# A change to a kernel

A Trainium2 kernel in raw Bass. Each change is traced through the code before it is run; then its result is given, and at the end why.

## The inputs

From the reference program:

~~~python
D_MODEL = 1024
BATCH = 1
SEQ = 1024
DEPTH = 1
D_CONV = 512
CONV_K = 3
N_HEADS = 8
HEAD_DIM = 64
D_ATTN = N_HEADS * HEAD_DIM
N_IDX_HEADS = 8
IDX_DIM = 64
TOPK_MAX = 256
Q_BLOCK = 128
N_BUCKETS = 32
MAX_EXACT = 16
MAX_DISTANCE = 128
D_FF = -(-8 * D_MODEL // (3 * 256)) * 256
EPS = 1e-6
PROJ_SIZES = (
    D_CONV, D_CONV, D_CONV,
    D_ATTN, HEAD_DIM, HEAD_DIM,
    N_IDX_HEADS * IDX_DIM, IDX_DIM,
    N_IDX_HEADS,
    D_MODEL, D_MODEL,
)
N_PROJ = int(sum(PROJ_SIZES))
PROJ_SPLITS = [int(v) for v in np.cumsum(PROJ_SIZES)[:-1]]
DEPTH_2 = 2
N_A = DEPTH_2 // 2
N_B = DEPTH_2 - N_A
EXPAND = 2
A_WIDTH = EXPAND * D_MODEL
POOL_WINDOWS = (2, 4, 8, 16)
N_POOL_GROUPS = len(POOL_WINDOWS)
GROUP_WIDTH = A_WIDTH // N_POOL_GROUPS
N_HEADS_2 = D_MODEL // HEAD_DIM
N_KV_HEADS = max(1, N_HEADS_2 // 8)
GQA_GROUPS = N_HEADS_2 // N_KV_HEADS
B_WIDTH = N_HEADS_2 * HEAD_DIM
WINDOW = 128
BLOCK = 128
NEG_INF = -1e30
_drawn_inputs = setup_inputs
def setup_inputs(seed=0):
    out = dict(first_inputs(seed))
    for name, value in second_inputs(seed + 1).items():
        if name != "x":
            out[name + "_2"] = value
    return out
def setup_inputs(seed=0):
    import zlib
    import numpy as np
    out = dict(_drawn_inputs(seed))
    spreads = {}
    factors = {'b_gate': 8.0,
     'g_ffn': 4.18,
     'g_final': 2.687,
     'norm_g_2': 4.14,
     'ada_b_2': 3.817,
     'a_scale_2': 3.036,
     'kv_norm_g_2': 8.0,
     'kv_ada_b_2': 8.0,
     'b_sinks_2': 37.023,
     'rel_bias_2': 3.197}
    for name, (base, spread) in spreads.items():
        noise = np.random.default_rng([zlib.crc32(name.encode()), seed]).standard_normal(out[name].shape)
        drawn = base * np.exp(spread * noise) if base else spread * noise
        out[name] = __import__('jax').numpy.asarray(drawn.astype(out[name].dtype))
    for name, factor in factors.items():
        out[name] = (out[name] * factor).astype(out[name].dtype)
    return out
~~~

## The kernel

This version passes the check below. Parts that the changes do not touch are left out, as marked.

~~~python
from contextlib import ExitStack
import numpy as np
import concourse.bass as bass
from concourse import mybir
F32 = mybir.dt.float32
FR = mybir.dt.float32r
ALU = mybir.AluOpType
ACT = mybir.ActivationFunctionType
AXX = mybir.AxisListType.X
S = 1024
NT = 8
T = 4096
# ... lines 13 to 28 left out
    def up(self, *events):
        self.n += self.step
        for event in events:
            self.table[event] = (self.name, self.n)
        return self.sem
class Ins:
    def then_inc(self, sem, n):
        return self
# ... lines 37 to 39 left out
    def wait_ge(self, signal, n):
        if signal is not None and self.passed.get(signal.name, 0) < n:
            self.e.wait_ge(signal.sem, n)
            self.passed[signal.name] = n
    def matmul(self, *a, **k):
        return self.e.matmul(*a, **k) if self.e else Ins()
    def transpose(self, *a, **k):
        return self.e.transpose(*a, **k) if self.e else Ins()
    def activation(self, *a, **k):
        return self.e.activation(*a, **k) if self.e else Ins()
    def tensor_tensor(self, *a, **k):
        return self.e.tensor_tensor(*a, **k) if self.e else Ins()
# ... lines 52 to 59 left out
    def memset(self, *a, **k):
        return self.e.memset(*a, **k) if self.e else Ins()
# ... lines 62 to 73 left out
def pipeline(n, stages):
    for s in range(min(lag for lag, _ in stages), n + max(lag for lag, _ in stages)):
        for lag, f in stages:
            if 0 <= s - lag < n:
                f(s - lag)
class Half:
    def __init__(self, ap):
        self.ap, self.before, self.taken = ap, [], 0
class Blocks:
    def __init__(self, name, hi, lo, f32):
        self.name, self.hi, self.lo, self.f32 = name, hi, lo, f32
# ... lines 85 to 91 left out
class Net:
# ... lines 93 to 97 left out
        self.sig = {}
        self.units = self.n_blocks = 0
    def tell(self, name, sem, step=1):
        self.sig[name] = Signal(self.table, name, sem, step)
        return self.sig[name]
    def at(self, *event):
        if self.dry:
            return None, 0
        name, n = self.table[event]
        return self.sig[name], n
    def sb(self, name, tile, cols=S, dt=F32, off=0, parts=128):
        key = (name, tile, dt)
        if key not in self.mem:
# ... lines 111 to 118 left out
    def setup(self):
# ... lines 120 to 127 left out
            self.mem["ps"] = [self.nc.alloc_psum_tensor(f"ps{i}", [128, S], F32) for i in range(4)]
        self.halves = [Half(t[:, h * 512:h * 512 + 512]) for t in self.mem["ps"] for h in (0, 1)]
        self.pool4, self.takes = [0, 1, 2, 3], 0
# ... lines 131 to 138 left out
        self.vec = small("vec", V_ALL)
# ... lines 140 to 159 left out
        self.ah = [m(f"ah{j}", j, FR) for j in range(NT)]
        self.al = [m(f"al{j}", 8 + j, FR) for j in range(NT)]
        self.qh = [m(f"qh{j}", 16 + j, FR) for j in range(4)]
        self.ql = [m(f"ql{j}", 20 + j, FR) for j in range(4)]
        self.KH, self.KL = m("kp0", 24, FR), m("kp2", 26, FR)
        self.kt, self.kt2 = m("kt", 33), m("kt2", 34)
        off = [0]
        for b in range(NT):
            off.append(off[-1] + (b + 1) * 128)
        smt = m("sm", 28, cols=off[-1])
# ... lines 170 to 176 stand in the diff
        self.ch = [m(f"ch{j}", 32 + j, FR) for j in range(4)]
        self.cl = [m(f"cl{j}", j, FR) for j in range(4)]
        self.oh = [m(f"oh{j}", 4 + j, FR) for j in range(4)]
        self.ol = [m(f"ol{j}", 12 + j, FR) for j in range(4)]
        self.X = [m(f"X{j}", 8 + j) for j in range(NT)]
        self.XO = [m(f"XO{j}", j) for j in range(NT)]
        self.B2 = self.seven("B2", {"B11": 8, "B21": 12, "T3": 16, "T2": 20, "T4": 24, "B22": 28, "T1": 32})
        self.B3 = self.seven("B3", {"B11": 16, "B21": 20, "T1": 24, "T3": 28, "T2": 32, "B22": 0, "T4": 4})
        self.mh = [m(f"mh{j}", 16 + j, FR) for j in range(8)]
        self.ml = [m(f"ml{j}", 24 + j, FR) for j in range(8)]
        self.bh = [m(f"bh{j}", 16 + j, FR) for j in range(NT)]
        self.bl = [m(f"bl{j}", 24 + j, FR) for j in range(NT)]
        self.bh2 = [m(f"bh2{j}", i, FR) for j, i in enumerate((4, 5, 6, 7, 0, 1, 16, 17))]
        self.bl2 = [m(f"bl2{j}", i, FR) for j, i in enumerate((32, 33, 34, 35, 2, 3, 18, 19))]
        gtile = [32, 33, 34, 35, 0, 1, 2, 3, 4, 5, 6, 7]
        self.G = [(m(f"gh{i}", 32 + i, FR), m(f"gl{i}", 2 + i, FR)) for i in range(4)]
        place = lambda i, d: (m(f"gp{i}", i, FR), m(f"gq{i}", i + d, FR))
# ... lines 194 to 225 left out
        self.hd = self.dram("hd", [22 * 128, S])
# ... lines 227 to 256 left out
    def take(self, e, key, wide=True, ring=None):
        self.takes += 1
        if ring is not None:
            place = [ring.pop(0)]
            ring.extend(place)
        elif wide:
            i = min(self.pool4, key=lambda i: max(h.taken for h in self.halves[2 * i:2 * i + 2]))
            place = self.halves[2 * i:2 * i + 2]
        else:
            place = [min((self.halves[2 * i + h] for i in self.pool4 for h in (0, 1)), key=lambda x: x.taken)]
        for half in place:
            for before in half.before:
                e.wait_ge(*self.at("free", before))
            half.before, half.taken = [key], self.takes
        self.places[key] = place[0].ap if len(place) == 1 else self.mem["ps"][i][:, :]
        return self.places[key]
    def ps(self, key):
        return self.places[key]
# ... lines 275 to 277 left out
        self.po, self.kept = self.halves[2 * i:2 * i + 2], i
# ... lines 279 to 295 left out
    def add_raw(self, name, tile, after=()):
        self.raws.append([(name, self.sb(f"raw{name}", tile)), tuple(after)])
    def add_slot(self, tile, after=()):
# ... lines 299 to 347 left out
        at = {kind: b0 + i for i, kind in enumerate(kinds)}
# ... lines 349 to 372 left out
    def sp_w(self, e, key, ahead=4):
# ... lines 374 to 382 left out
    def act_w(self, e, key, ahead=6):
        while self.n_act < self.upto(key, ahead):
# ... lines 385 to 390 left out
            e.activation(self.block_hi(b)[:, 0:n], src, ACT.Copy).then_inc(self.sig["whi"].up(("bhi", b)), 1)
            self.n_act += 1
    def block_sums(self, e, b, signal):
        kind, u, c, n, pair = self.blocks[b]
        u, v, at = pair
        r0, r1 = self.raw_of[u][1], self.raw_of[v][1]
        low, high = slice(0, 512), slice(512, 1024)
        for event in self.slot_free[b]:
# ... lines 399 to 407 left out
        e.tensor_tensor(self.block_sum(b), x, y, ALU.add).then_inc(signal.up(("wsum", b)), 1)
# ... lines 409 to 419 left out
        end, at = self.upto(key, ahead), self.made_by[who]
# ... lines 421 to 438 left out
    def pool_w(self, e, key, ahead=6):
        self.low_w(e, "pool", key, ahead, self.sig["wlo"])
    def dve_w(self, e, key, ahead=6):
        self.low_w(e, "dve", key, ahead, self.sig["vwlo"])
    def gemm(self, e, key, u, acts, halves=(0, 1), col0=0, m=128, hooks={}, end=True, wide=True):
# ... lines 444 to 446 left out
        for k in range(nk):
# ... lines 448 to 451 left out
            hi, lo, ready = acts[k]
# ... lines 453 to 472 left out
        for before in half.before:
            e.wait_ge(*self.at("free", before))
        self.takes += 1
        half.before, half.taken = [key], self.takes
        self.places[key] = self.mem["ps"][i][:, :]
        return self.places[key]
    def gemm2(self, e, keys, us, acts, h, m=(128, 128), hooks={}):
        outs = [self.take_half(e, key, i, h) for i, key in enumerate(keys)]
        c = slice(h * 512, h * 512 + 512)
        for k in range(NT):
            hi, lo, ready = acts[k]
# ... lines 484 to 501 left out
    def prods(self, e, o, L, R, first, last):
        for i, (a, b) in enumerate(((L[0], R[0]), (L[0], R[1]), (L[1], R[0]))):
            ins = e.matmul(o, a, b, start=first and i == 0, stop=last and i == 2)
        return ins
    def by_norm(self, nm, hi, lo, p=(0, 0)):
# ... lines 507 to 510 left out
    SEVEN = {"P1": ("A11", "B11", "a"), "Q5": ("s1", "T1", "d"), "Q6": ("s2", "T2", "b"), "Q7": ("s3", "T3", "c"),
             "P2": ("A12", "B21", "a"), "P3": ("s4", "B22", "d"), "Q4": ("A22", "T4", "c")}
    ONTO = {"P2": "p1", "P3": "V", "Q4": "c22"}
    def pe_block(self, e, key, name, b, B):
        block, bank = self.SEVEN[name][1:]
# ... lines 516 to 531 left out
    def pe_pair(self, e, key, w0, w1, B, hooks={}):
        u, at = self.pair(key, w0, w1)
# ... lines 534 to 552 left out
        for event in free:
            e.wait_ge(*self.at(*event))
        e.activation(to, self.ps((key, "a")), ACT.Copy).then_inc(self.sig["evac"].up(("p1", key)), 1)
    def dve_uv(self, e, key, o):
        vec, U, V = self.sig["vec"], o[:, 0:512], o[:, 512:1024]
# ... lines 558 to 563 left out
    def dve_c22(self, e, key, o):
        V = o[:, 512:1024]
# ... lines 566 to 568 left out
    def dve_c12(self, e, key, o, to, free=()):
        e.wait_ge(*self.at("U", key))
        e.wait_ge(*self.at("prod", key, "P3"))
        for event in free:
# ... lines 573 to 575 left out
    def dve_c21(self, e, key, o):
        U = o[:, 0:512]
# ... lines 578 to 608 left out
        marks = [("acc", nm.name, a, h, j), ("sqfree", nm.name, i)]
# ... lines 610 to 620 left out
    def pe_sums(self, e, nm, h, ring=None):
# ... lines 622 to 634 left out
        vec = self.sig["vec"]
# ... lines 636 to 648 left out
        marks = [("rstd", nm.name, h)] + ([] if diagonal else [("free", ("sums", nm.name, h))])
# ... lines 650 to 689 left out
    def dve_steps(self, e, nm, p, h, g, lo, hi, shift=None, after=(), turned=False, tiles=None):
# ... lines 691 to 729 left out
    def act_steps(self, e, nm, p, h, hi, shift=None, after=(), tiles=None):
# ... lines 731 to 746 left out
    def pool_scaled(self, e, nm, p, h, lo, hi, hooks={}, tiles=range(NT)):
# ... lines 748 to 755 left out
    def act_square2(self, e, nm, j, h, event, first=()):
        c, i = slice(h * 512, h * 512 + 512), 8 * h + j
        e.wait_ge(*self.at(*event))
        for before in first if i < 4 else [("prod", "sq", nm.name, (i - 4) // 8, (i - 4) % 8)]:
# ... lines 760 to 775 left out
        vec, r = self.sig["vec"], self.r8s(nm, h)
# ... lines 777 to 805 left out
        for event in events:
# ... lines 807 to 811 left out
    def dve_scale(self, e, nm, j, h, g, before=()):
# ... lines 813 to 815 left out
        for event in before:
            e.wait_ge(*self.at(*event))
        marks = [("scaled", nm.name, h, j)]
# ... lines 819 to 824 left out
    def block_low(self, e, B, block, i, src, shift=None):
        e.wait_ge(*self.at("sethi", B.name, block, i))
        done = self.sig["vlo"].up(("setlo", B.name, block, i))
        hi = B.hi[block][i].bitcast(F32)
# ... lines 829 to 851 left out
    def dve_set1(self, e, nm, B, g, after, hooks={}, shift=None):
        vec = self.sig["vec"]
# ... lines 854 to 856 left out
        for event in after:
# ... lines 858 to 897 left out
    def act_set1(self, e, nm, B, after, hooks={}, shift=None):
        x1 = [nm.X[j][:, 512:1024] for j in range(NT)]
        for event in after:
# ... lines 901 to 945 left out
        e.tensor_tensor(o, o, self.quot[:, :], ALU.mult).then_inc(self.sig["vec"].up((event + "q", key)), 1)
# ... lines 947 to 955 left out
        A, C, sig = self.A, self.C, self.sig
# ... lines 957 to 1025 left out
    def act_start(self, e):
# ... lines 1027 to 1037 left out
        turned = lambda *tile: lambda: self.act_turned(e, *tile)
# ... lines 1039 to 1056 left out
        vec, nm = self.sig["vec"], self.n1
# ... lines 1058 to 1085 left out
        e.tensor_copy(self.vec[:, :], self.ps("vec")[:, 0:V_ALL]).then_inc(vec.up(("vec",), ("free", "vec")), 1)
        square(4)
        e.wait_ge(*self.at("vec"))
        self.dve_scaled(e, nm, 0, 0, self.v(V_GMIX), self.al, self.ah, turned=True, hooks={
            1: lambda: square(6), 3: lambda: square(7), 4: lambda: mean(1), 5: lambda: rest(1)})
        self.dve_scaled(e, nm, 1, 1, self.v(V_GMIX), self.al, self.ah, turned=True)
    def pool_scaled1(self, e):
        self.pool_scaled(e, self.n1, 0, 0, self.al, self.ah)
    def pe_first_two(self, e, keys, w8s, hi, lo, nm, p, m=(128, 128), hooks=None, turns=False, rstd=True):
# ... lines 1095 to 1106 left out
    def pe_index(self, e):
        W = self.A["w_in"][0]
        turned = lambda *tiles: lambda: self.pe_rest(e, *tiles)
# ... lines 1110 to 1142 left out
        for event in self.norm1_over():
# ... lines 1144 to 1154 left out
        for event in after:
# ... lines 1156 to 1158 left out
    def k_lo(self, e, i, signal):
        e.wait_ge(*self.at("khi", i))
        e.tensor_tensor(self.KL[:, :], self.kt2[:, :], self.KH[:, :].bitcast(F32), ALU.subtract).then_inc(
            signal.up(("klo", i)), 1)
    def act_index(self, e):
        self.act_w(e, self.IK, 4)
        self.act_w(e, self.IQ0, 4)
        for event in self.norm1_over():
            e.wait_ge(*self.at(*event))
        e.wait_ge(*self.at("prod", "ik"))
        e.activation(self.kt[0:72, :], self.ps("ik")[0:72, :], ACT.Copy).then_inc(
            self.sig["evac"].up(("kt0",), ("free", "ik")), 1)
        for j in range(4):
# ... lines 1172 to 1175 left out
            e.activation(self.qh[j][:, :], self.ps(("iq", j))[:, :], ACT.Copy).then_inc(
# ... lines 1177 to 1181 left out
        for event in self.norm1_over():
# ... lines 1183 to 1195 left out
    def dve_q_lo(self, e, j):
        e.wait_ge(*self.at("iqh", j))
        e.wait_ge(*self.at("xd", 4 + j))
        e.scalar_tensor_tensor(out=self.ql[j][:, :], in0=self.ps(("iq", j))[:, :], scalar=1.0,
                               in1=self.qh[j][:, :].bitcast(F32), op0=ALU.mult, op1=ALU.subtract).then_inc(
# ... lines 1201 to 1213 left out
        ps = [self.take(e, key, W > 512) for key in keys]
# ... lines 1215 to 1220 left out
    def act_scores(self, e):
        for b in range(2, NT):
            W = (b + 1) * 128
            for hd in range(8):
                i = (b - 2) * 8 + hd
                e.wait_ge(*self.at("prod", ("score", b, hd)))
                if i >= 5:
                    e.wait_ge(*self.at("tfree", i - 5))
                e.activation(self.tmp[i % 5][:, 0:W], self.ps(("score", b, hd))[:, 0:W], ACT.Relu).then_inc(
                    self.sig["evac"].up(("relu", b, hd), ("free", ("score", b, hd))), 1)
    def dve_scores(self, e):
        vec = self.sig["vec"]
        for b in range(2, NT):
            W = (b + 1) * 128
            for hd in range(8):
# ... lines 1236 to 1238 left out
                e.wait_ge(*self.at("relu", b, hd))
# ... lines 1240 to 1242 left out
                else:
                    e.wait_ge(*self.at("sm", b, hd - 1))
                    e.scalar_tensor_tensor(out=self.SM[b], in0=r[:, 0:W], scalar=w, in1=self.SM[b], op0=ALU.mult,
                                           op1=ALU.add).then_inc(vec.up(("tfree", i), ("sm", b, hd)), 1)
# ... lines 1247 to 1261 left out
    def pool_scores(self, e):
        gps = self.sig["gps"]
        for event in self.norm1_over():
            e.wait_ge(*self.at(*event))
        for b in range(2, NT):
            e.wait_ge(*self.at("sm", b, 7))
            d = self.SM[b][:, b * 128:b * 128 + 128]
            e.affine_select(out=d, in_=d, compare_op=ALU.is_ge, fill=FUT, base=0, pattern=[[-1, 128]],
                            channel_multiplier=1).then_inc(gps.up(("future", b)), 1)
# ... lines 1271 to 1277 left out
    def sp_conv(self, e):
        for j in range(4):
            for name in ("cc", "cx", "cb"):
                self.sp_w(e, (name, j))
            e.wait_ge(*self.at("conv", j))
# ... lines 1283 to 1285 left out
    def act_copy(self, e, key, i, func=ACT.Copy, **k):
# ... lines 1287 to 1295 left out
    def pool_conv(self, e):
        gps = self.sig["gps"]
        for j in range(4):
# ... lines 1299 to 1305 left out
            e.tensor_tensor(x1[:, :], x1[:, :], x2[:, :], ALU.mult).then_inc(gps.up(("u", j)), 1)
            e.wait_ge(*self.at("u", j))
            e.wait_ge(*self.at("tfree", i + 2 - 5))
            e.tensor_scalar(y[:, :], x1[:, :], w[2], None, ALU.mult).then_inc(gps.up(("y", j, 0)), 1)
            for sh in (1, 2):
                e.wait_ge(*self.at("y", j, sh - 1))
                e.tensor_scalar(x2[:, 0:S - sh], x1[:, 0:S - sh], w[2 - sh], None, ALU.mult).then_inc(
# ... lines 1313 to 1315 left out
                e.tensor_tensor(y[:, sh:S], y[:, sh:S], x2[:, 0:S - sh], ALU.add).then_inc(gps.up(*marks), 1)
# ... lines 1317 to 1319 left out
            e.tensor_tensor(y[:, :], y[:, :], x3[:, :], ALU.mult).then_inc(gps.up(("conv", j), ("tfree", i + 3)), 1)
# ... lines 1321 to 1353 left out
    def act_flip(self, e, name, T):
        for i in range(2):
            e.wait_ge(*self.at("prod", (name, i)))
            e.activation(T[:, i * 1024:i * 1024 + 1024], self.ps((name, i)), ACT.Copy).then_inc(
# ... lines 1358 to 1375 left out
    def act_qkv(self, e):
# ... lines 1377 to 1380 left out
        e.activation(self.kt[:, :], self.ps("kv"), ACT.Copy).then_inc(self.sig["evac"].up(("kt1",), ("free", "kv")), 1)
        self.act_k_hi(e, 1, [("prod", self.INDEXED)])
        for j in range(3):
# ... lines 1384 to 1388 left out
            e.activation(self.qh[j][:, :], self.tmp[i % 5][:, :], ACT.Copy).then_inc(self.sig["ahi"].up(("qhi", j)), 1)
            if j == 1:
                self.act_flip(e, "t1", self.T1)
    def dve_qkv(self, e):
        for hd in range(8):
            t = self.T1[:, hd * 256:hd * 256 + 256]
            e.wait_ge(*self.at("flipped", "t1", hd // 4))
            e.tensor_scalar(t, t, self.T1[:, hd * 256:hd * 256 + 1], 8.0, ALU.subtract, ALU.mult).then_inc(
                self.sig["vec"].up(("t1", hd)), 1)
    def pool_qkv(self, e):
        self.pool_w(e, "kv")
        self.k_lo(e, 1, self.sig["plo"])
        for j in range(4):
            self.pool_w(e, ("q", j), 4 if j == 3 else 6)
            if j < 3:
                i = self.QT + j
                e.wait_ge(*self.at("qhi", j))
                e.tensor_tensor(self.ql[j][:, :], self.tmp[i % 5][:, :], self.qh[j][:, :].bitcast(F32),
                                ALU.subtract).then_inc(self.sig["plo"].up(("qlo", j), ("tfree", i)), 1)
    ITEMS1 = [(b, hd) for b in range(NT) for hd in range(8)]
    PROJECTED = ("prod", ("q", 3))
    EARLY = 6
    def half_projected(self):
        return ("bused", self.first[self.unit_no[("q", 3)]])
    def pe_values_pads(self, e, key, src, src_event):
        p = self.take(e, key)
        e.wait_ge(*self.at(*src_event))
# ... lines 1416 to 1442 stand in the diff
            b, hd = self.ITEMS1[n]
            if n % 2 or (late and n < self.EARLY):
                return
            for event in (("qhi", hd // 2), ("qlo", hd // 2), *self.KEYS1):
                e.wait_ge(*self.at(*event))
            c, qh, ql = slice(b * 128, b * 128 + 128), self.qh[hd // 2], self.ql[hd // 2]
            for part, (s0, s1) in enumerate(self.parts1(b)):
                ps = [self.take(e, ("s", n + k, part), ring=self.p_score) for k in (0, 1)]
                for i, (q, k) in enumerate(((qh, self.KH), (qh, self.KL), (ql, self.KH))):
                    for p, r in zip(ps, (slice(0, 64), slice(64, 128))):
                        ins = e.matmul(p[:, 0:s1 - s0], q[r, c], k[r, s0:s1], start=i == 0, stop=i == 2)
                ins.then_inc(self.sig["prod"].up(*(("prod", ("s", n + k, part)) for k in (0, 1))), 1)
        def turn(n):
            b, hd = self.ITEMS1[n]
            L = self.LA[n % 7]
            e.wait_ge(*self.at("soft", n))
            for part, i0, i1 in self.turns1(b):
                p = self.take(e, ("p", n, part), ring=self.p_turn)
                for i in range(i0, i1):
                    ins = e.transpose(p[:, (i - i0) * 128:(i - i0) * 128 + 128], L[:, i * 128:i * 128 + 128],
                                      self.ident[:, :])
                marks = [("prod", ("p", n, part))]
                if i1 == b + 1:
                    marks += [("lfree", n)] + [("tfree", self.AT + 59 + i) for i in range(5) if self.last_of(i) == n]
# ... lines 1467 to 1489 stand in the diff
        score(0, False)
        score(2, False)
        u = self.unit(("q", 3), self.w8(self.A["w_in"][0], C_Q + 128 * 3))
        self.gemm(e, ("q", 3), u, self.by_norm(self.n1, self.ah, self.al, (0, 1)), hooks={5: lambda: score(4, False)})
        pipeline(64, [(0, score), (4, turn), (6, lambda n: values(n, 1)), (5, lambda n: values(n, 0))])
    KEYS1 = (("klo", 1),)
    def parts1(self, b):
        W = (b + 1) * 128
        cut = min(512, W - 256)
# ... lines 1499 to 1506 stand in the diff
        def norm(n, late=True):
            if n % 2 and not (late and n < 4):
                W, L = (self.ITEMS1[n][0] + 1) * 128, self.LA[n % 7]
                e.wait_ge(*self.at("share", n))
# ... lines 1511 to 1528 stand in the diff
            W, L = (self.ITEMS1[n][0] + 1) * 128, self.LA[n % 7]
            mf, mx, sm, rs = self.st1(n)
            e.wait_ge(*self.at("top", n))
            e.activation(L[:, 0:W], L[:, 0:W], ACT.Exp, bias=mx, scale=-1.0, accum_out=sm).then_inc(
                self.sig["evac"].up(("exp", n)), 1)
        def conv(n):
            if n < 63:
                return
            e.wait_ge(*self.at("top", 63))
            for j in range(4):
                e.wait_ge(*self.at("chl", j))
                e.activation(self.ch[j][:, :], self.tmp[(self.CH + j) % 5][:, :], ACT.Copy).then_inc(
                    self.sig["ahi"].up(("chi", j)), 1)
        self.act_w(e, ("q", 3), 4)
        for n in range(4):
# ... lines 1544 to 1562 stand in the diff
    def dve_attend(self, e):
        vec = self.sig["vec"]
        def norm(n, late=True):
            if late and n < self.EARLY:
                return
            mf, mx, sm, rs = self.st1(n)
            e.wait_ge(*self.at("exp", n))
            e.reciprocal(rs, sm).then_inc(vec.up(("share", n)), 1)
        def top_far(n):
            b = self.ITEMS1[n][0]
            (s0, s1), L = self.parts1(b)[0], self.LA[n % 7]
            if b > 1:
# ... lines 1575 to 1578 left out
                e.tensor_tensor_reduce(L[:, 0:s1], self.ps(("s", n, 0))[:, 0:s1], self.SM[b][:, 0:s1], -0.125, 3.0e38,
                                       ALU.add, ALU.min, self.st1(n)[0]).then_inc(
                    vec.up(("far", n), ("free", ("s", n, 0))), 1)
        def top_near(n, late=True):
            if late and n < self.EARLY:
                return
            b, hd = self.ITEMS1[n]
            parts, L = self.parts1(b), self.LA[n % 7]
# ... lines 1587 to 1590 left out
            if b > 1:
                e.wait_ge(*self.at("near", n))
                e.wait_ge(*self.at("far", n))
                near = L[:, s0:s1]
            else:
# ... lines 1596 to 1599 left out
                    e.wait_ge(*self.at("lfree", n - 7))
                near = self.T1[:, hd * 256 + 256 - s1:hd * 256 + 256]
            e.tensor_tensor_reduce(L[:, s0:s1], self.ps(key)[:, 0:s1 - s0], near, -0.125, mf if b > 1 else 3.0e38,
                                   ALU.add, ALU.min, mx).then_inc(vec.up(("top", n), ("free", key)), 1)
        def turned(n):
            for part, PH, PL, src in self.turned1(n):
                e.wait_ge(*self.at("ph", n, part))
# ... lines 1607 to 1618 stand in the diff
            norm(n, False)
        e.wait_ge(*self.at("qhi", 3))
# ... lines 1621 to 1627 stand in the diff
        e.affine_select(out=t1, in_=t1, compare_op=ALU.is_ge, fill=NEG, base=0, pattern=[[0, 8], [-1, 128]],
                        channel_multiplier=1).then_inc(self.sig["gps"].up(("t1c",)), 1)
        def near(n):
            b, hd = self.ITEMS1[n]
            if b < 2:
                return
            W, L, s0 = (b + 1) * 128, self.LA[n % 7], self.parts1(b)[1][0]
# ... lines 1635 to 1637 left out
            if s0 < W - 256:
                e.tensor_scalar(L[:, s0:W - 256], self.SM[b][:, s0:W - 256], 1.0, None, ALU.mult)
            e.tensor_tensor(L[:, W - 256:W], self.T1[:, hd * 256:hd * 256 + 256], self.SM[b][:, W - 256:W],
                            ALU.add).then_inc(self.sig["gps"].up(("near", n)), 1)
        def norm(n, late=True):
            if n % 2 == 0 and not (late and n < self.EARLY):
                W, L = (self.ITEMS1[n][0] + 1) * 128, self.LA[n % 7]
                e.wait_ge(*self.at("share", n))
                e.tensor_scalar(L[:, 0:W], L[:, 0:W], self.st1(n)[3], None, ALU.mult).then_inc(
# ... lines 1647 to 1658 stand in the diff
            for side in (0, 1):
                for j in (j0, j0 + 1):
                    yield side, j, i
                    i += 1
    def pe_branch(self, e):
        a = self.made(self.ch, self.cl, [[("chi", j), ("clo", j)] for j in range(4)])
        b = self.made(self.oh, self.ol, [[("ohi", j), ("olo", j)] for j in range(4)])
        for j0 in range(0, 8, 2):
            for side, acts in ((0, a), (1, b)):
                w = self.A[("w_branch_a", "w_branch_b")[side]][0]
                u = self.unit(("branch", side, j0), self.w8(w, 128 * j0, 256, nk=4))
                for j in (j0, j0 + 1):
                    self.gemm(e, ("br", side, j), u, acts, col0=128 * (j - j0), end=j > j0)
# ... lines 1672 to 1690 left out
    def act_branch(self, e):
        for event in self.ATTENDED:
            e.wait_ge(*self.at(*event))
        for j in range(4):
            e.activation(self.oh[j][:, :], self.OT[:, j * S:j * S + S], ACT.Copy).then_inc(
                self.sig["ahi"].up(("ohi", j)), 1)
        for j0 in range(0, 8, 2):
            for side in (0, 1):
                self.act_w(e, ("branch", side, j0))
                if side:
                    for j in (j0, j0 + 1):
                        e.wait_ge(*self.at("merged", j))
                        e.activation(self.mh[j][:, :], self.merged(j), ACT.Copy).then_inc(
# ... lines 1704 to 1706 left out
    def conv_lo(self, e, j, signal):
        e.wait_ge(*self.at("chi", j))
        e.tensor_tensor(self.cl[j][:, :], self.tmp[(self.CH + j) % 5][:, :], self.ch[j][:, :].bitcast(F32),
                        ALU.subtract).then_inc(signal.up(("clo", j), ("tfree", self.CH + j)), 1)
    def dve_branch(self, e):
        vec = self.sig["vec"]
        e.wait_ge(*self.at("pv", 31))
        for j in range(2):
            self.conv_lo(e, j, self.sig["vlo"])
        for j in range(4):
            e.wait_ge(*self.at("ohi", j))
            e.tensor_tensor(self.ol[j][:, :], self.OT[:, j * S:j * S + S], self.oh[j][:, :].bitcast(F32),
                            ALU.subtract).then_inc(self.sig["vlo"].up(("olo", j)), 1)
        for side, j, i in self.branch_order():
# ... lines 1721 to 1725 left out
            if side:
                e.wait_ge(*self.at("gated", 1, j))
                e.tensor_tensor(self.merged(j), self.merged(j), s[:, :], ALU.add).then_inc(
                    vec.up(("merged", j), ("tfree", i)), 1)
    def pool_branch(self, e):
        for event in self.ATTENDED:
# ... lines 1732 to 1734 left out
        for j0 in range(0, 8, 2):
            for side in (0, 1):
                self.pool_w(e, ("branch", side, j0))
                if side:
                    for j in (j0, j0 + 1):
                        i = self.BR + 4 * (j // 2) + j % 2
                        e.wait_ge(*self.at("mhi", j))
                        e.tensor_tensor(self.ml[j][:, :], self.merged(j), self.mh[j][:, :].bitcast(F32),
                                        ALU.subtract).then_inc(self.sig["plo"].up(("mlo", j), ("tfree", i)), 1)
# ... lines 1744 to 1764 left out
    def dve_update(self, e, nm, name, h, j, before, gate=None, squares=True):
# ... lines 1766 to 1768 left out
        for event in before:
            e.wait_ge(*self.at(*event))
        marks = ("sum", nm.name, h, j), ("free", (name, h, j))
        if gate is None:
            e.tensor_tensor(X[:, c], X[:, c], p, ALU.add).then_inc(self.sig["vec"].up(*marks), 1)
        else:
            e.scalar_tensor_tensor(out=X[:, c], in0=p, scalar=gate(j), in1=X[:, c], op0=ALU.mult,
                                   op1=ALU.add).then_inc(self.sig["vec"].up(*marks), 1)
        if not nm.two and squares:
            self.dve_square(e, nm, j, h)
    def pe_out(self, e):
        acts = self.made(self.mh, self.ml, [[("mhi", j), ("mlo", j)] for j in range(NT)])
        W = self.A["w_out"][0]
# ... lines 1782 to 1812 left out
        for event in self.branch_over():
# ... lines 1814 to 1846 left out
    def pe_down(self, e, name, g, W, rows, tiles, places, hooks={}):
# ... lines 1848 to 1856 left out
    def pe_ffn(self, e):
        A, B = self.A, self.B2
# ... lines 1859 to 1889 left out
    def sp_ffn(self, e):
        self.sp_w(e, (("ff", 0), "begin"), 4)
        for f in range(self.NF):
# ... lines 1893 to 1910 left out
            e.dma_start(self.hd[f * 128:f * 128 + 128, :], self.hidden_place(f)[1][:, :]).then_inc(
# ... lines 1912 to 1923 left out
        for event in self.down_free(f):
# ... lines 1925 to 1937 left out
    def act_ffn(self, e):
        B = self.B2
# ... lines 1940 to 2004 left out
        B, vec = self.B2, self.sig["vec"]
# ... lines 2006 to 2110 left out
        for event in [("adasum", c - 2)] if c >= 2 else self.set_done(self.B2):
# ... lines 2112 to 2114 left out
    def dve_ada(self, e, steps):
        vec = self.sig["vec"]
        for c in steps:
            acc = self.ada_acc[c // 8 % 2]
            w, row = self.ada[c % 2], self.cact[:, c % 8:c % 8 + 1]
# ... lines 2120 to 2137 left out
    def pe_join(self, e):
        tiles = self.group(5)
        acts = self.made(*zip(*(self.GP[f] for f in tiles)), [[("ghi", "down", f), ("glo", "down", f)] for f in tiles])
        W = self.A["w_ffn_down"][0]
# ... lines 2142 to 2183 left out
    def pe_pool(self, e):
        A, B = self.A, self.B3
# ... lines 2186 to 2209 left out
    def pe_group(self, e, g):
        W = self.A["a_w_group_2"][0, g]
        us = [self.unit(("y", 4 * g + k), self.w8(W, 128 * k, 256, nk=4)) for k in (0, 2)]
        out = {}
        for part in ((0, 1, 2), (3,)) if g == 3 else ((0, 1, 2, 3),):
            for m in range(4):
                if part[0] == 0:
                    out[m] = self.take(e, ("y", 4 * g + m))
                for k in part:
# ... lines 2219 to 2222 left out
                    hi, lo = self.PO[k]
# ... lines 2224 to 2278 left out
    def act_pool(self, e):
        B, evac, ahi = self.B3, self.sig["evac"], self.sig["ahi"]
# ... lines 2281 to 2332 left out
        key = ("uz", t)
        e.wait_ge(*self.at("prod", key, "P2"))
        for event in self.u_free(t):
# ... lines 2336 to 2363 left out
        B, vec = self.B3, self.sig["vec"]
# ... lines 2365 to 2440 left out
        vec, g, w = self.sig["vec"], t // 4, 2 << t // 4
# ... lines 2442 to 2444 left out
        for event in [("prod", ("y", 4 * g - 1))] if g else self.set_done(self.B3):
# ... lines 2446 to 2460 left out
    def dve_pooled(self, e, t):
        H, L = self.PO[t % 4]
# ... lines 2463 to 2479 left out
    def pe_keys(self, e):
        acts = self.made(*zip(*(self.GA[t] for t in range(12, 16))),
                         [[("ghi", "pool", t), ("glo", "pool", t)] for t in range(12, 16)])
        W = self.A["a_w_out_2"][0]
# ... lines 2484 to 2559 left out
        for part, (tile, row) in enumerate(zip(self.qb[j % 2], (j, 16 + j))):
# ... lines 2561 to 2572 left out
        for event in self.POOL_TMP:
# ... lines 2574 to 2668 left out
    def dve_keys(self, e):
        for event in self.POOL_TMP:
            e.wait_ge(*self.at(*event))
        n4 = self.n4
        update = lambda h, j, squares=True: self.dve_update(e, n4, "pl", h, j, [("px", j, 2)], self.md(16), squares=squares)
# ... lines 2674 to 2699 left out
        e.tensor_scalar(self.nsk[:, :], self.sk[:, :], -1.0, None, ALU.mult).then_inc(self.sig["vec"].up(("nsk",)), 1)
        for j in range(8):
            hi, lo = (i for i, _, _ in self.b_tiles(j))
# ... lines 2703 to 2716 left out
        for event in self.POOL_TMP:
# ... lines 2718 to 2762 left out
        ps = [self.take(e, ("s2", n, odd), ring=self.p_score) for odd in (0, 1)]
        for event in (("q2hi", j), ("q2lo", j), ("k2lo", j // 4)):
# ... lines 2765 to 2773 left out
    def pe_window(self, e):
# ... lines 2775 to 2779 left out
        def turned(n):
            if n:
                turn(n)
        def turn(n):
            L = self.tmp[n % 4]
# ... lines 2785 to 2791 left out
        def values(n):
# ... lines 2793 to 2798 left out
            for odd in (0, 1):
                e.wait_ge(*self.at("p2lo", n, odd))
                for blk, c0, c1, p0 in ((2 * m, 0, 256, 128), (2 * m + 1, 128, 256, 384), (2 * m - 1, 0, 128, 0)):
                    if blk < 0:
                        continue
                    V, pc = [self.v2(j // 4, low, blk, odd) for low in (0, 1)], slice(odd * 512 + p0, odd * 512 + p0 + c1 - c0)
# ... lines 2805 to 2809 left out
        self.p_turn, self.p_out = h[0:3], h[3:4]
# ... lines 2811 to 2829 left out
    def act_exps2(self, e, n):
        L = self.tmp[n % 4]
        mm, sm, es, rd = self.st2(n)
        for odd, i, k, o in self.each2(n):
# ... lines 2834 to 2839 left out
    def act_window(self, e):
        def exps(n):
            if n >= 2:
                self.act_exps2(e, n)
        def turned(n):
# ... lines 2845 to 2849 left out
        def stored(n):
# ... lines 2851 to 2857 left out
    def dve_window(self, e):
        vec = self.sig["vec"]
        def top(n):
            j, m = self.ITEMS2[n]
            L, mm = self.tmp[n % 4], self.st2(n)[0]
# ... lines 2863 to 2877 left out
        def norm(n):
# ... lines 2879 to 2881 left out
        def turned_low(n):
            PH, PL = self.pt2[n % 2]
# ... lines 2884 to 2888 left out
        def stored(n):
# ... lines 2890 to 2895 left out
    def pool_window(self, e):
        def norm(n):
# ... lines 2898 to 2912 left out
            e.tensor_tensor(sm, sm, es, ALU.add).then_inc(self.sig["gps"].up(("all2", n)), 1)
# ... lines 2914 to 2925 left out
    def pe_final(self, e):
        self.pe_turn_out_wait = None
        acts = [(self.o2h[j], self.o2l[j], [[("z2hi", 2 * j + 1), ("z2lo", 2 * j + 1)]] * 2) for j in range(NT)]
        W = self.A["b_w_out_2"][0]
# ... lines 2930 to 2944 left out
        for event in self.WINDOWED:
# ... lines 2946 to 2961 left out
    def act_final(self, e):
        for event in self.WINDOWED:
            e.wait_ge(*self.at(*event))
        def row(i):
# ... lines 2966 to 2989 left out
    def dve_final(self, e):
        for event in self.WINDOWED:
            e.wait_ge(*self.at(*event))
        row = lambda i: lambda: self.dve_row(e, i)
# ... lines 2994 to 3101 left out
    for part in (count.pe, count.sp, count.act, count.dve, count.pool):
# ... lines 3103 to 3155 left out
~~~

## The check

Each version is built for the chip and then run in the instruction-level simulator with its race detector on. The run must end, and the outputs must be finite and agree with the reference within bounds. A version can fail by a data race, a semaphore race, a deadlock, NaN or inf, wrong values, a read of memory that it has not written, or a refusal by the build. The simulator fills memory that was never written with NaN and refuses most reads of bytes that still belong to an earlier tile.

## Change 1, to the kernel above

~~~diff
--- before.py
+++ after.py
@@ -170,7 +170,8 @@
         self.SM = [smt[:, off[b]:off[b + 1]] for b in range(NT)]
         self.T1 = m("t1", 34, cols=2048)
         self.LA = [self.tmp[(self.AT + i) % 5] for i in range(5)] + [m("la5", 25), m("la6", 27)]
-        self.VE, self.VO, self.VLE, self.VLO = (m(f"vp{i}", i, FR) for i in range(4))
+        self.VS = m("vs", 0, FR)
+        self.OS = [m(f"os1{i}", 3, F32, 256, 1024 * i) for i in range(2)]
         self.pt1 = [(m(f"pth{i}", (4, 12)[i], FR, cols=2048), m(f"ptl{i}", (6, 14)[i], FR, cols=2048))
                     for i in range(2)]
         self.OT = m("ot", 8, cols=4096)
@@ -1416,27 +1417,21 @@
         for i in range(NT):
             ins = e.transpose(p[:, i * 128:i * 128 + 128], src[:, i * 128:i * 128 + 128], self.ident[:, :])
         ins.then_inc(self.sig["prod"].up(("prod", key)), 1)
-    def value_pads(self, key, pads, row):
+    def value_parts(self, key, row):
         v = self.ps(key)[:, :].rearrange("p (i c) -> p i c", c=128)[:, :, row:row + 64]
-        for n, (H, L, c) in enumerate(((pads[0], pads[1], 0), (pads[2], pads[3], 64))):
-            yield n, v, *(x[:, :].rearrange("p (i c) -> p i c", c=128)[:, :, c:c + 64] for x in (H, L))
-    def act_value_pads(self, e, key, pads, row, after):
+        VS = self.VS[:, :].rearrange("p (i c) -> p i c", c=128)
+        return v, VS[:, :, 0:64], VS[:, :, 64:128]
+    def act_values(self, e, key, row, after):
+        v, hi, lo = self.value_parts(key, row)
         e.wait_ge(*self.at("prod", key))
         for event in after:
             e.wait_ge(*self.at(*event))
-        for n, v, h, l in self.value_pads(key, pads, row):
-            e.activation(h, v, ACT.Copy).then_inc(self.sig["ahi"].up(("vhi", key, n)), 1)
-    def dve_value_pads(self, e, key, pads, row):
-        for n, v, h, l in self.value_pads(key, pads, row):
-            e.wait_ge(*self.at("vhi", key, 1))
-            marks = [("vlo", key, n)] + ([("free", key)] if n else [])
-            e.tensor_tensor(l, v, h.bitcast(F32), ALU.subtract).then_inc(self.sig["vlo"].up(*marks), 1)
-    def pool_zero_v(self, e, pads, event, after):
-        for x in after:
-            e.wait_ge(*self.at(*x))
-        for p, h in pads:
-            ins = e.memset(p[:, :].rearrange("p (i c) -> p i c", c=128)[:, :, h:h + 64].bitcast(F32), 0.0)
-        ins.then_inc(self.sig["gps"].up(event), 1)
+        e.activation(hi, v, ACT.Copy).then_inc(self.sig["ahi"].up(("vhi", key)), 1)
+    def dve_values(self, e, key, row):
+        v, hi, lo = self.value_parts(key, row)
+        e.wait_ge(*self.at("vhi", key))
+        e.tensor_tensor(lo, v, hi.bitcast(F32), ALU.subtract).then_inc(
+            self.sig["vlo"].up(("vlo", key), ("free", key)), 1)
     def pe_attend(self, e):
         self.pe_values_pads(e, "v1", self.kt, ("kt1",))
         def score(n, late=True):
@@ -1467,23 +1462,22 @@
                 ins.then_inc(self.sig["prod"].up(*marks), 1)
         def values(n, part):
             b, hd = self.ITEMS1[n]
-            if n % 4 < 2:
+            if n % 2 == 0:
                 return
-            odd = hd % 2
-            if not odd and part == 0:
-                self.take(e, ("o", n // 4), ring=self.p_out)
-            po = self.ps(("o", n // 4))
-            V = (self.VO, self.VLO) if odd else (self.VE, self.VLE)
-            PH, PL = self.pt1[odd]
-            for event in (("zv1",), ("vlo", "v1", 1), ("pl", n - 2), ("pl", n)):
+            p = n // 2
+            if part == 0:
+                self.take(e, ("o", p), ring=self.p_out)
+            po = self.ps(("o", p))[:, 0:256]
+            PH, PL = self.pt1[p % 2]
+            for event in (("vlo", "v1"), ("pl", n - 1), ("pl", n)):
                 e.wait_ge(*self.at(*event))
             mid = (b + 2) // 2
             for i in (range(mid, b + 1) if part else range(mid)):
-                c, c2 = slice(i * 128, i * 128 + 128), slice(i * 256, i * 256 + 256)
-                ins = self.prods(e, po[:, 0:256], (V[0][:, c], V[1][:, c]), (PH[:, c2], PL[:, c2]),
-                                 odd == 0 and i == 0, odd == 1 and i == b)
+                V, c2 = self.VS[:, i * 128:i * 128 + 128], slice(i * 256, i * 256 + 256)
+                e.matmul(po, V, PH[:, c2], start=i == 0, stop=False)
+                ins = e.matmul(po, V, PL[:, c2], start=False, stop=i == b)
                 if i == b:
-                    ins.then_inc(self.sig["prod"].up(("pv", self.pv(n))), 1)
+                    ins.then_inc(self.sig["prod"].up(("pv", p)), 1)
         tiles = sorted(self.pool4, key=lambda i: max(x.taken for x in self.halves[2 * i:2 * i + 2]))
         h = [self.halves[2 * i + k] for i in tiles for k in (0, 1)]
         self.p_score, self.p_turn, self.p_out = h[2:6], h[6:8] + h[0:1], h[1:2]
@@ -1499,8 +1493,6 @@
         return [(0, cut), (cut, W)] if cut > 0 else [(0, W)]
     def turns1(self, b):
         return [(0, 0, 4), (1, 4, b + 1)] if b > 3 else [(0, 0, b + 1)]
-    def pv(self, n):
-        return n // 4 * 2 + n % 2
     def last_of(self, i):
         return max(n for n in range(64) if n % 7 == (59 + i) % 5)
     def act_attend(self, e):
@@ -1511,18 +1503,16 @@
                 e.activation(L[:, 0:W], L[:, 0:W], ACT.Copy, scale=self.st1(n)[3]).then_inc(
                     self.sig["evac"].up(("soft", n)), 1)
         def turned(n):
-            e.wait_ge(*(self.at("pv", self.pv(n - 4)) if n >= 4 else self.at(*self.PROJECTED)))
+            e.wait_ge(*(self.at("pv", n // 2 - 2) if n >= 4 else self.at(*self.PROJECTED)))
             for part, PH, PL, src in self.turned1(n):
                 e.wait_ge(*self.at("prod", ("p", n, part)))
                 e.activation(PH, src, ACT.Copy).then_inc(self.sig["ahi"].up(("ph", n, part)), 1)
         def stored(n):
-            b, hd = self.ITEMS1[n]
-            if n % 4 == 3:
-                j0 = hd // 4 * 2
-                o = self.OT[:, :].rearrange("p (j t) -> p j t", j=4)[:, j0:j0 + 2, b * 128:b * 128 + 128]
-                e.wait_ge(*self.at("pv", self.pv(n)))
-                e.activation(o, self.ps(("o", n // 4))[:, 0:256].rearrange("p (j t) -> p j t", j=2), ACT.Copy).then_inc(
-                    self.sig["evac"].up(("ot", n // 4), ("free", ("o", n // 4))), 1)
+            if n % 2:
+                p = n // 2
+                e.wait_ge(*self.at("pv", p))
+                e.activation(self.OS[p % 2][:, :], self.ps(("o", p))[:, 0:256], ACT.Copy).then_inc(
+                    self.sig["evac"].up(("ocopy", p)), 1)
         def exps(n, late=True):
             if late and n < self.EARLY:
                 return
@@ -1544,19 +1534,19 @@
             exps(n, False)
             if n > 1:
                 norm(2 * n - 3, False)
-        self.act_value_pads(e, "v1", (self.VE, self.VLE, self.VO, self.VLO), 64, [self.half_projected()])
+        self.act_values(e, "v1", 64, [self.half_projected()])
         exps(4, False)
         exps(5, False)
         self.act_w(e, ("q", 3))
         e.wait_ge(*self.at(*self.PROJECTED))
         e.wait_ge(*self.at("prod", self.INDEXED))
         e.activation(self.qh[3][:, :], self.ps(("q", 3))[:, :], ACT.Copy).then_inc(self.sig["ahi"].up(("qhi", 3)), 1)
-        pipeline(64, [(4, turned), (2, norm), (7, stored), (0, exps), (4, conv)])
+        pipeline(64, [(7, stored), (4, turned), (2, norm), (0, exps), (4, conv)])
     def st1(self, n):
         return [self.st[:, (n % 8) * 8 + i:(n % 8) * 8 + i + 1] for i in range(4)]
     def turned1(self, n):
         b, hd = self.ITEMS1[n]
-        PH, PL = (p[:, :].rearrange("p (i h c) -> p i h c", h=2, c=128)[:, :, n // 2 % 2, :] for p in self.pt1[n % 2])
+        PH, PL = (p[:, :].rearrange("p (i h c) -> p i h c", h=2, c=128)[:, :, n % 2, :] for p in self.pt1[n // 2 % 2])
         for part, i0, i1 in self.turns1(b):
             src = self.ps(("p", n, part))[:, 0:(i1 - i0) * 128].rearrange("p (i c) -> p i c", c=128)
             yield part, PH[:, i0:i1, :], PL[:, i0:i1, :], src
@@ -1607,12 +1597,21 @@
                 marks = [("free", ("p", n, part))] + ([("pl", n)] if part == len(self.turns1(self.ITEMS1[n][0])) - 1 else [])
                 e.scalar_tensor_tensor(out=PL, in0=src, scalar=1.0, in1=PH.bitcast(F32), op0=ALU.mult,
                                        op1=ALU.subtract).then_inc(self.sig["vlo"].up(*marks), 1)
+        def folded(n):
+            if n % 2:
+                (b, hd), p = self.ITEMS1[n], n // 2
+                o = self.OT[:, hd // 2 * S + b * 128:hd // 2 * S + b * 128 + 128]
+                po, s = self.ps(("o", p)), self.OS[p % 2]
+                e.wait_ge(*self.at("ocopy", p))
+                e.tensor_tensor(o[0:64, :], po[64:128, 0:128], s[0:64, 0:128], ALU.add)
+                e.tensor_tensor(o[64:128, :], po[0:64, 128:256], s[64:128, 128:256], ALU.add).then_inc(
+                    vec.up(("ot", p), ("free", ("o", p))), 1)
         for n in range(4):
             top_near(n, False)
             if n:
                 norm(n - 1, False)
         norm(3, False)
-        self.dve_value_pads(e, "v1", (self.VE, self.VLE, self.VO, self.VLO), 64)
+        self.dve_values(e, "v1", 64)
         for n in (4, 5):
             top_near(n, False)
         for n in (4, 5):
@@ -1621,7 +1620,7 @@
         e.scalar_tensor_tensor(out=self.ql[3][:, :], in0=self.ps(("q", 3))[:, :], scalar=1.0,
                                in1=self.qh[3][:, :].bitcast(F32), op0=ALU.mult, op1=ALU.subtract).then_inc(
             self.sig["vlo"].up(("qlo", 3), ("free", ("q", 3))), 1)
-        pipeline(64, [(0, top_far), (2, norm), (0, top_near), (4, turned)])
+        pipeline(64, [(7, folded), (0, top_far), (2, norm), (0, top_near), (4, turned)])
     def pool_attend(self, e):
         t1 = self.T1[:, :].rearrange("p (h c) -> p h c", h=8)[:, :, 128:256]
         e.wait_ge(*self.at("t1", 7))
@@ -1647,12 +1646,10 @@
                     self.sig["gps"].up(("soft", n)), 1)
         norm(0, False)
         norm(2, False)
-        self.pool_zero_v(e, ((self.VE, 64), (self.VLE, 64), (self.VO, 0), (self.VLO, 0)), ("zv1",),
-                         [self.half_projected()])
         norm(4, False)
         self.pool_w(e, ("q", 3))
         pipeline(64, [(-2, near), (2, norm)])
-    ATTENDED = (("pv", 31), ("ot", 15), ("pl", 63))
+    ATTENDED = (("pv", 31), ("ot", 31), ("pl", 63))
     def branch_order(self):
         i = self.BR
         for j0 in range(0, 8, 2):
~~~

### Trace

1. The diff, in order.
- Setup: `VE, VO, VLE, VLO` (tiles 0 to 3) become `VS` (tile 0, FR) and two `OS` tiles of 256 F32 in tile 3, offsets 0 and 1024.
- Pad helpers and `pool_zero_v` go; `value_parts`, `act_values` and `dve_values` pack hi in columns 0:64 and lo in 64:128 of each block.
- `values` in `pe_attend` runs for every odd `n`, with `p = n // 2`; two matmuls per block into one bank.
- `pv()` goes. ACT: `turned` waits on `n // 2 - 2`; `stored` copies to `OS`, event `ocopy`, and moves first in the pipeline.
- `turned1`: buffer by pair, slot by `n % 2`.
- DVE: new `folded` at lag 7, events `ot` and `free o` on `vec`.
- Pool: zeroing and its wait removed. `ATTENDED` takes `("ot", 31)`.

2. Arithmetic of the pack. A matmul gives `lhsT.T @ rhs`, so `po` rows 0:64 hold Vhi·P and rows 64:128 hold Vlo·P, with P summed over `PH` and `PL`. Columns 0:128 belong to the even head (`n % 2 == 0`) and 128:256 to the odd one, since `turned1` writes slot `n % 2` of each 256-column block and `c2 = slice(i * 256, i * 256 + 256)` reads both. `folded` forms `po[64:128, 0:128] + s[0:64, 0:128]`: low plus high for the even head, into rows 0:64. The second forms high from `po[0:64, 128:256]` plus low from `s[64:128, 128:256]`, into rows 64:128. The column `hd // 2 * S + b * 128` equals the old `j0`/`j0 + 1` layout, with parity choosing the row half. The values agree; lo·lo is an added small term.

3. Start flags. For b=0, `mid = 1`: part 0 runs i=0, where PH has start and PL has stop and increments `pv`; part 1 has an empty range and never touches `ins`. For b=7, `mid = 4`: part 0 runs 0..3, part 1 runs 4..7 and increments at i=7. Is a second group open in that bank? `p_out` is `h[1:2]`, one bank, outside `p_score` and `p_turn`, and each group ends before the next take. The start flag clears only this bank.

4. Operand rules for `folded`. Each instruction has one PSUM input and one SBUF input. The Trainium skill's Vector page allows one PSUM tensor input, and its refusal for differing start partitions compares SBUF inputs only; `po` at 64 beside `s` at 0 is one SBUF input. The hang model also needs two SBUF inputs. Starts are 0 and 64 for 64 partitions, F32 out to SBUF. `VS` hi is written by an ACT copy and lo by a subtract, both to FR, as the removed pads were.

5. Is every byte of `VS` written before use? `(i c)` with c=128 gives eight blocks; hi fills 0:64, lo 64:128, all eight. PE waits `("vlo", "v1")`, and the DVE write follows `("vhi", key)`. The missing `zv1` has no byte left to protect.

6. Tile 0 held `ah[0]`. `act_values` keeps `self.half_projected()`, the same guard the old tile-0 pad had. Pool lost that wait; its following lines, `norm(4)`, `pool_w` and the pipeline, write `LA` and weight lows, with `share` printed in `norm`, and none of them depends on tiles 0 to 3.

7. Tile 3. `OS` is first written in `stored(1)` after `pv 0`, which PE issues after the whole q3 gemm, so `ah[3]` is finished. Each copy is 1024 bytes; two at 0 and 1024 fit in the 4096-byte tile if the offset counts bytes. The body of `sb` and the definition of `m` are left out, so neither that unit nor the positional order is shown; 256 × 4 matches bytes. At the end `cl[3]` reuses tile 3: `dve_branch` makes only j=0,1 (tiles 0 and 1) after `pv 31`, and Pool, the other maker, first waits `ATTENDED`, now including `ot 31`, the last read of `OS`.

8. Can ACT overwrite `OS[p % 2]` before `folded` of p−2 read it? `stored` waits only `pv p`. PE began group p after `take` waited `free ("o", p-1)`, incremented by the second add for p−1, which follows the p−2 adds on DVE, a strict FIFO engine. The event chain DVE, PE, ACT orders it.

9. The first add in `folded` carries no increment. Its successor's increment releases both `ot` and `free`. DVE is strict FIFO, and the skill says the next op ordinarily does not start until the pipe drains; a held second instruction starts only when earlier ones finished. Here the output moves from quadrant 0 to quadrant 2, so it is held. The earlier add is complete when the later increments.

10. `pt1` reuse: pair p' uses buffer `p' % 2`; `turned(n)` with n ≥ 4 waits `pv` of pair p'−2. For n=4 that is pv 0, buffer 0, correct; n=5 likewise; n=63 waits pv 29. For n<4 the wait is `PROJECTED`, which covers tiles 4 to 7 and 12 to 15. DVE writes PL after `ph`, and PE waits `pl` of n−1 and n.

11. Deadlock. At PE trip s: score(s), turn(s−4), values(s−6, 1), values(s−5, 0). Group p runs at s=2p+6 and 2p+7; group p+1 starts at s=2p+8 and needs `folded(2p+1)`, first in DVE trip 2p+8. That needs `stored(2p+1)`, first in ACT trip 2p+8, which needs `pv p` from PE trip 2p+7. Does an earlier DVE or ACT item need PE past that place? DVE trip 2p+7 needs scores 2p+6 and 2p+7 (PE trip 2p+6) and `ph(2p+3)`, from PE turn(2p+3) in trip 2p+7. ACT trip 2p+7 needs the same turn and `pv p−1`. ACT `turned(2p+4)` comes after `stored` in trip 2p+8 and needs `pv p`, already past.

12. First trip, p=0: values(1,0) at PE s=6 needs `pl 1`, DVE trip 5, from turn(1) at PE trip 5. Middle, p=15: group 16 at PE 38 needs DVE 38, ACT 38, PE 37. The score at PE trip 38 needs tops of 36 and 37, DVE trip 37, before this. Last, p=31: part 1 at s=69, `stored(63)` and `folded(63)` at s=70, inside range(0, 71). No cycle forms.

13. The turn ring of three: with two parts, turn(n) part 1 needs the free of n−1 part 0, from DVE trip n+3. That trip opens with `folded(n-4)`, needing PE trip n+2 at most; PE is at n+4, so the wait ends.

14. Bank conflicts: ACT reads `po` after `pv`, DVE after `ocopy`, PE writes after `free`. Each access is chained. `oh` (tiles 4 to 7) and `ol` follow `ATTENDED` and `ohi`.

15. Leftover users: callers of the removed helpers, or of `("ot", 15)` in left-out lines, cannot be seen. Every printed use is replaced, and the second attention reads `self.v2` tiles of its own.

16. Weighing. No printed line yields a fault. The riskiest new access is the ACT overwrite of `OS`, closed by the `free` wait in `take`. What remains open is the offset unit of `OS` and hidden callers. The forecast is a pass.

Verdict before the run: it passes the check (chance of passing: 82 in 100).

### Result

The version passed the check. It also gave the right result on a Trainium2 chip.

## Why change 1 passed

A near version failed with a data race:

~~~text
PsumBankConflict: PSUM bank conflict (core 0): Activation READ(ps3) and the earlier PE WRITE(ps3) both use PSUM bank 7, partitions 0-31, and nothing orders them: the earlier instruction is PE instruction #2192 and engine Activation is only synchronized with PE instructions through #2190.
Prior Instruction I-4360 :  PE Matmult out=[dt.float32@ps3_set+768:[[1024, 128], [1, 256]]] in=[dt.float32r@ptl1_155_set:[[2048, 128], [1, 256]], dt.float32r@vs_149_set:[[1024, 128], [1, 128]]] start_tensor_calc=False stop_tensor_calc=True tile_size=(128, 128) tile_position=(0, 0)  update:S[s_prod]++1
[cut]
~~~

From that version to this one (the hunks that bear on the fault; 3 others are left out):

~~~diff
--- before.py
+++ after.py
@@ -1467,6 +1467,6 @@
             p = n // 2
             if part == 0:
-                self.take_out1(e, p)
-            po = self.ps(("o", p))
+                self.take(e, ("o", p), ring=self.p_out)
+            po = self.ps(("o", p))[:, 0:256]
             PH, PL = self.pt1[p % 2]
             for event in (("vlo", "v1"), ("pl", n - 1), ("pl", n)):
@@ -1494,11 +1494,4 @@
     def turns1(self, b):
         return [(0, 0, 4), (1, 4, b + 1)] if b > 3 else [(0, 0, b + 1)]
-    def take_out1(self, e, p):
-        bank = self.p_out[0]
-        for event in [("free", x) for x in bank.before] if p == 0 else [("free", ("o", p - 2))] if p > 1 else []:
-            e.wait_ge(*self.at(*event))
-        self.takes += 1
-        bank.before, bank.taken = [("o", p - 1), ("o", p)], self.takes
-        self.places["o", p] = bank.ap[:, p % 2 * 256:p % 2 * 256 + 256]
     def last_of(self, i):
         return max(n for n in range(64) if n % 7 == (59 + i) % 5)
~~~

The tightest place is the single output bank in `p_out` (`h[1:2]`). PE writes it, ACT copies it in `stored`, and DVE reads it in `folded`. `self.take(e, ("o", p), ring=self.p_out)` makes PE wait on `free` of `("o", p-1)` before group p. The second add of `folded` raises that event, and that add follows `ocopy`, which follows `pv`. One pair therefore owns the bank at a time.

The near version instead used `take_out1`. It placed pair p at `p % 2 * 256` in the same bank and, for p > 1, waited only on `("free", ("o", p - 2))`. PE could write pair p while ACT still read pair p-1.

The message fits this. The write goes to `ps3_set+768`, 256 columns, which is the second half of bank 7, so p is odd; the buffer is `ptl1`. Activation is synchronized only through #2190, while the write is #2192. The Activation instruction is cut, so a read of pair p-1 in `stored` is likely.

The rule is in the Trainium skill's PSUM page: two engines must not access one bank and quadrant together, even at disjoint columns. The message enforces the same rule.

The `folded` operands are also legal, with one PSUM and one SBUF input each. `OS` is protected by the same `free` chain.

The trace in hindsight. The forecast was right. Steps 8 and 14 decided it: the `free` wait inside `take`, which orders PE after both readers of the bank. Step 16 named the `OS` overwrite as the riskiest access, closed by that same wait; the near version broke on the bank itself.

Step 11 is false in "`pv p` from PE trip 2p+7" for b=0 (p = 0 to 3): `mid` is 1, part 1 is empty, so `pv` rises in trip 2p+6. The order still holds. Step 4 credits the limit of one PSUM tensor input to the Vector page; it is stated on the PSUM page, and the operands do keep it.

Steps 6, 7 and 15 rest partly on left-out lines: most of the body of `low_w`, which `pool_w` calls, the offset unit of `OS`, and hidden callers. The pass settles that the kernel builds and that those doubts cause no failure.

To carry over. When a change makes a PSUM output bank turn over more often, check that the wait before each new write covers every reader of the whole bank, because disjoint column halves of one bank still conflict.
